# A change to a kernel

A Trainium2 kernel in raw Bass. Each change is traced through the code before it is run; then its result is given, and at the end why.

## The inputs

From the reference program:

~~~python
D_MODEL = 1024
BATCH = 1
SEQ = 2048
DEPTH = 1
HEAD_DIM = 64
ATT_Q_HEADS = 6
ATT_KV_HEADS = 2
ATT_GROUP = ATT_Q_HEADS // ATT_KV_HEADS
RET_HEADS = 6
POOL_WIDTH = D_MODEL - (ATT_Q_HEADS + RET_HEADS) * HEAD_DIM
POOL_WINDOWS = (2, 4, 8, 16)
POOL_GROUPS = len(POOL_WINDOWS)
POOL_GROUP_WIDTH = POOL_WIDTH // POOL_GROUPS
WINDOW = 128
BLOCK = 128
RET_CHUNK = 128
N_BUCKETS = 32
MAX_DISTANCE = 128
D_FF = 4 * D_MODEL
RMS_EPS = 1e-6
ROPE_BASE = 10000.0
NEG_INF = -1e30
ATT_Q_W = ATT_Q_HEADS * HEAD_DIM
ATT_KV_W = ATT_KV_HEADS * HEAD_DIM
RET_W = RET_HEADS * HEAD_DIM
IN_SIZES = (ATT_Q_W, ATT_KV_W, ATT_KV_W, RET_W, RET_W, RET_W, RET_W, POOL_WIDTH)
IN_WIDTH = sum(IN_SIZES)
SPLIT_POINTS = tuple(int(v) for v in np.cumsum(IN_SIZES)[:-1])
MIX_WIDTH = ATT_Q_W + RET_W + POOL_WIDTH
kernel_name = "hybrid_swa_retention_pool_block"
_drawn_inputs = setup_inputs
def setup_inputs(seed: int = 0) -> dict:
    key = jax.random.key(seed)
    ks = jax.random.split(key, 12)
    f32 = jnp.float32
    nrm = lambda k, s: jax.random.normal(k, s, dtype=f32)
    return {
        "x": nrm(ks[0], (BATCH, SEQ, D_MODEL)),
        "attn_norm_g": 1.0 + 0.1 * nrm(ks[1], (DEPTH, D_MODEL)),
        "w_in": nrm(ks[2], (DEPTH, D_MODEL, IN_WIDTH)) * D_MODEL ** -0.5,
        "attn_sinks": 0.5 * nrm(ks[3], (DEPTH, ATT_Q_HEADS)),
        "rel_bias": 0.5 * nrm(ks[4], (N_BUCKETS, ATT_Q_HEADS)),
        "pool_w": nrm(ks[5], (DEPTH, POOL_GROUPS, POOL_GROUP_WIDTH, POOL_GROUP_WIDTH)) * POOL_GROUP_WIDTH ** -0.5,
        "pool_scale": 1.0 + 0.1 * nrm(ks[6], (DEPTH, POOL_WIDTH)),
        "w_out": nrm(ks[7], (DEPTH, MIX_WIDTH, D_MODEL)) * MIX_WIDTH ** -0.5,
        "mlp_norm_g": 1.0 + 0.1 * nrm(ks[8], (DEPTH, D_MODEL)),
        "w_up": nrm(ks[9], (DEPTH, D_MODEL, D_FF)) * D_MODEL ** -0.5,
        "w_down": nrm(ks[10], (DEPTH, D_FF, D_MODEL)) * D_FF ** -0.5,
        "final_norm_g": 1.0 + 0.1 * nrm(ks[11], (D_MODEL,)),
    }
def setup_inputs(seed=0):
    import zlib
    import numpy as np
    out = dict(_drawn_inputs(seed))
    spreads = {}
    factors = {'attn_sinks': 8.0}
    for name, (base, spread) in spreads.items():
        noise = np.random.default_rng([zlib.crc32(name.encode()), seed]).standard_normal(out[name].shape)
        drawn = base * np.exp(spread * noise) if base else spread * noise
        out[name] = __import__('jax').numpy.asarray(drawn.astype(out[name].dtype))
    for name, factor in factors.items():
        out[name] = (out[name] * factor).astype(out[name].dtype)
    return out
~~~

## The kernel

This version passes the check below. Parts that the changes do not touch are left out, as marked.

~~~python
from contextlib import ExitStack
import numpy as np
import concourse.bass as bass
from concourse import mybir
P = 128
D = 1024
SEQ = 2048
HEAD = 64
NQH, NKV, NRET = 6, 2, 6
GROUP = NQH // NKV
POOLW = 256
WINDOWS = (2, 4, 8, 16)
# ... lines 13 to 18 left out
C = D // P
QT = 512
NQ = SEQ // QT
NB = QT // P
HT = 1024
NH = SEQ // HT
HB = HT // P
RING = 6
STAGE = 3
NU = 27
NG = FF // (2 * P)
TABW = 2 * NB * HEAD + 32
PADW = 16
# ... lines 32 to 43 left out
T_GROUP, T_UP1, T_OA, T_OR, NT = 6, 22, 23, 31, 39
# ... lines 45 to 50 left out
SLOT = [3, 4, 5, 0, 1, 2] + 2 * [3, 4, 5, 0, 1, 2] + [4, 5, 3, 0, 1, 2, 4, 5, 0]
M_SLOT = (0, 1, 3, 2)
def slot_owner(u):
    same = [v for v in range(min(u, NU)) if SLOT[v] == SLOT[u % NU]]
    if same:
        return True, same[-1]
    return False, max(v for v in range(NU) if SLOT[v] == SLOT[u])
class Events:
    def __init__(self, sem, per, by=1):
        self.sem, self.per, self.by = sem, per, by
# ... lines 61 to 63 left out
    def now(self, r, i):
        return r * (self.per * self.by) + (self.per + i + 1) * self.by
    def before(self, r, i):
        return r * (self.per * self.by) + (i + 1) * self.by
def build(nc, x, wmix, wmlp, cst, tab, onehot, gmix, gmlp, gfin, sinks, rel_bias, pool_w, pool_scale, out):
    x2_dram = nc.dram_tensor("x2_dram", (SEQ, D), F32).ap()
    rows_dram = nc.dram_tensor("bias_rows_dram", (NQH, P * 384), F32).ap()
    with ExitStack() as ctx:
# ... lines 72 to 77 left out
        ring_hi = sb("ring_hi", [P, RING, 1024], F32R)
        ring_lo = sb("ring_lo", [P, RING, 1024], F32R)
# ... lines 80 to 92 left out
        with ExitStack() as mem:
# ... lines 94 to 99 left out
            hT_hi = ms("hT_hi", [P, C, QT], F32R)
            hT_lo = ms("hT_lo", [P, C, QT], F32R)
# ... lines 102 to 148 left out
        with ExitStack() as mem:
# ... lines 150 to 154 left out
            h2T_hi = ml("h2T_hi", [P, C, HT], F32R)
            h2T_lo = ml("h2T_lo", [P, C, HT], F32R)
# ... lines 157 to 161 left out
        bank = [ps(f"bank{i}") for i in range(8)]
        dense = bank[0:3]
        S0, S1, T0, T1, OB = bank[3], bank[4], bank[5], bank[6], bank[7]
        up_bank = bank[4:8]
        down_bank = bank[0:4]
# ... lines 167 to 190 left out
        wlo_done = Events(sem("wlo_done"), NU)
        tile_done = Events(sem("tile_done"), NT)
        z_evac = Events(sem("z_evac"), T_OA)
        x2_evac = Events(sem("x2_evac"), NT - T_OA)
# ... lines 195 to 198 left out
        sc_done = Events(sem("sc_done"), 16)
        max_done = Events(sem("max_done"), 8)
        nmax_done = Events(sem("nmax_done"), 8)
        sde_done = Events(sem("sde_done"), 8)
        exp_done = Events(sem("exp_done"), 32)
        den_done = Events(sem("den_done"), 8)
        rinv_done = Events(sem("rinv_done"), 8)
        pn_done = Events(sem("pn_done"), 24)
        ptr_done = Events(sem("ptr_done"), 8)
        pt_evac = Events(sem("pt_evac"), 16)
        o_done = Events(sem("o_done"), 8)
        yAhi_done = Events(sem("yAhi_done"), 8)
        yAlo_done = Events(sem("yAlo_done"), 8)
        rotA_done = Events(sem("rotA_done"), 4)
        rotB_done = Events(sem("rotB_done"), 8)
        qk_done = Events(sem("qk_done"), 4)
        kz_done = Events(sem("kz_done"), 4)
        qktr_done = Events(sem("qktr_done"), 8)
        qkT_evac = Events(sem("qkT_evac"), 8)
        rs_done = Events(sem("rs_done"), 8)
        pm_done = Events(sem("pm_done"), 8)
        ro_done = Events(sem("ro_done"), 4)
        ru_done = Events(sem("ru_done"), 4)
        rg_done = Events(sem("rg_done"), 4)
        R_done = Events(sem("R_done"), 8)
        osb_done = Events(sem("osb_done"), 4)
        sqr_done = Events(sem("sqr_done"), 4)
        th_done = Events(sem("th_done"), 4)
        ss6_done = Events(sem("ss6_done"), 4)
        v6_done = Events(sem("v6_done"), 8)
        r6_done = Events(sem("r6_done"), 4)
        s6_done = Events(sem("s6_done"), 4)
        gate_done = Events(sem("gate_done"), 4)
        ya_done = Events(sem("ya_done"), 4)
        y_done = Events(sem("y_done"), 4)
        ytr_done = Events(sem("ytr_done"), 4)
        yRhi_done = Events(sem("yRhi_done"), 4)
        yRlo_done = Events(sem("yRlo_done"), 4)
        win_done = Events(sem("win_done"), 6)
        pool16_done = Events(sem("pool16_done"), 8)
        pooled_done = Events(sem("pooled_done"), 4)
        mix_done = Events(sem("mix_done"), 2)
        yPhi_done = Events(sem("yPhi_done"), 2)
        yPlo_done = Events(sem("yPlo_done"), 2)
        fg_full = sem("fg_full")
        gain2_full = sem("gain2_full")
        m_x_full = [Events(sem(f"m_x_full{b}"), 1, 16) for b in range(HB)]
        m_out = [Events(sem(f"m_out{b}"), 1, 16) for b in range(HB)]
        m_st_full = [Events(sem(f"m_st_full{s}"), 2, 16) for s in range(2)]
        sq2_done = Events(sem("sq2_done"), NB)
        var2_done = Events(sem("var2_done"), NB)
        rstd2_done = Events(sem("rstd2_done"), NB)
        m_raw = [Events(sem(f"m_raw{k}"), 2, 16) for k in range(4)]
        m_sq = Events(sem("m_sq"), HB)
        m_var = Events(sem("m_var"), HB)
        m_rstd = Events(sem("m_rstd"), HB)
        m_xn = Events(sem("m_xn"), HB)
        m_xtr = Events(sem("m_xtr"), 2 * HB)
        m_xhi = Events(sem("m_xhi"), 2 * HB)
        m_xlo = Events(sem("m_xlo"), 2 * HB)
        m_whi = Events(sem("m_whi"), 4)
        m_wlo = Events(sem("m_wlo"), 4)
        m_up = Events(sem("m_up"), 4)
        m_relu = Events(sem("m_relu"), 4)
        m_rsq = Events(sem("m_rsq"), 4)
        m_uhi = Events(sem("m_uhi"), 4)
        m_ulo = Events(sem("m_ulo"), 4)
        m_down = Events(sem("m_down"), 16)
        m_acc = Events(sem("m_acc"), 16)
# ... lines 268 to 275 stand in the diff
        zeta = small[:, 0:6]
        xi2 = small[:, 6:12]
        xih = small[:, 12:18]
        invw = small[:, 18:20]
        def kz_view(b):
            return zt[:, b, 384:768]
        def osb_view(b):
            return zt[:, b, 0:384]
        def cos_of(b):
            return tabs[:, b * HEAD:(b + 1) * HEAD]
        def sin_of(b):
            return tabs[:, NB * HEAD + b * HEAD:NB * HEAD + (b + 1) * HEAD]
        def icnt_of(cc):
            return tabs[:, 2 * NB * HEAD + 16 * cc:2 * NB * HEAD + 16 * cc + 16]
        block = ctx.enter_context(nc.Block())
        @block.sync
        def _(sp):
            for e in m_out:
                sp.sem_inc(e.sem, e.primed)
            for e in [tab_full, *x_full, *st_full, *m_x_full, *m_raw]:
                sp.sem_inc(e.sem, e.primed)
            for e in m_st_full:
                sp.sem_inc(e.sem, 16)
            sp.dma_start(xn[:, 0, :], x[0:P, :]).then_inc(x_full[0].sem, 16)
            sp.dma_start(oneh, onehot).then_inc(s_rel, 16)
            sp.wait_ge(s_init, 1)
            sp.dma_start(relb[0:NBUCKET, :], rel_bias).then_inc(s_rel, 16)
            sp.dma_start(mhalf[:, :], cview("mhalf")).then_inc(s_ident, 16)
            sp.dma_start(epsc[:, :], cview("eps")).then_inc(s_ident, 16)
            sp.dma_start(ident[:, :], cview("ident")).then_inc(s_ident, 16)
            sp.dma_start(grow[:, :], gmix.to_broadcast([P, D])).then_inc(s_gain, 16)
            for b in range(1, NB):
                sp.dma_start(xn[:, b, :], x[b * P:(b + 1) * P, :]).then_inc(x_full[b].sem, 16)
            for u in range(STAGE):
                sp.dma_start(stage[:, u, :], wmix[u]).then_inc(st_full[u].sem, 16)
            sp.dma_start(cmask[:, :], cview("mask")).then_inc(s_const, 16)
            sp.dma_start(gch[:, :], cview("gchunk")).then_inc(s_const, 16)
            sp.dma_start(small[:, 0:20], cst[:, CST["zeta"][0]:CST["invw"][1]]).then_inc(s_const, 16)
            sp.dma_start(sinkb[:, :], sinks.to_broadcast([P, NQH])).then_inc(s_const, 16)
            sp.dma_start(pscale[:, :], pool_scale).then_inc(s_const, 16)
            sp.wait_ge(s_pm, 1)
            for g in range(4):
                a = HEAD * (g % 2)
                sp.dma_start(poolw[a:a + HEAD, g // 2, a:a + HEAD], pool_w[g]).then_inc(s_const, 16)
            sp.wait_ge(s_brow, NQH)
            sp.dma_start(rows_dram.rearrange("h (p m) -> p h m", m=384), rrow).then_inc(s_rowst, 16)
            sp.wait_ge(s_rowst, 16)
            for h in range(NQH):
                src = rows_dram[h:h + 1, P - 1:P - 1 + P * 383].rearrange("a (p m) -> (a p) m", m=383)
                sp.dma_start(bias[:, h, :], src[:, 0:2 * P]).then_inc(s_bias, 16)
            def mixer_loads(q, last):
                sp.wait_ge(qk_done.sem, qk_done.before(q, 3))
                sp.wait_ge(pool16_done.sem, pool16_done.before(q, 7))
                sp.dma_start(tabs[:, :], tab[bass.ds(q * P, P), :]).then_inc(tab_full.sem, 16)
                def load_weights(u):
                    sp.wait_ge(wlo_done.sem, wlo_done.now(q, u - STAGE))
                    sp.dma_start(stage[:, u % STAGE, :], wmix[u % NU]).then_inc(st_full[u % STAGE].sem, 16)
                for u in range(STAGE, NU if last else NU + 1):
                    load_weights(u)
                if last:
                    sp.wait_ge(xn_done.sem, xn_done.now(q, NB - 1))
                    sp.dma_start(grow[:, :], gmlp.to_broadcast([P, D])).then_inc(gain2_full, 16)
                for b in range(NB):
                    if b == 3 and not last:
                        load_weights(NU + 1)
                        load_weights(NU + 2)
                    if b < 3:
                        sp.wait_ge(tile_done.sem, tile_done.now(q, T_OR - 1))
                    else:
# ... lines 345 to 353 left out
            sp.wait_ge(wlo_done.sem, wlo_done.now(NQ - 1, NU - 1))
# ... lines 355 to 407 left out
        def _(pool):
            for e in (wlo_done, rstd_done, rstd2_done, var2_done, m_rstd, var_done, m_var, rotB_done, kz_done,
# ... lines 410 to 421 left out
            def split_lo(q, u):
                pool.wait_ge(whi_done.sem, whi_done.now(q, u))
                if u == 26:
                    pool.wait_ge(wlo_done.sem, wlo_done.now(q, 25))
                s = SLOT[u % NU]
                pool.tensor_tensor(ring_lo[:, s, :], stage[:, u % STAGE, :], ring_hi[:, s, :].bitcast(F32),
                                   ALU.subtract).then_inc(wlo_done.sem, 1)
# ... lines 429 to 440 left out
            def rot_b(q, b):
# ... lines 442 to 451 left out
                dst = qk2[:, b % 2, :].rearrange("p (h i two) -> p h i two", h=12, two=2)
                sn = sin_of(b).rearrange("p (a i two) -> p a i two", a=1, two=2)
                for e in range(2):
                    pool.tensor_tensor(dst[:, :, :, e], src[:, :, :, 1 - e],
# ... lines 456 to 474 left out
            def windows(q, cc):
# ... lines 476 to 482 left out
                for n, step in enumerate((1, 2) if cc == 0 else (1, 2, 4, 8)):
                    dst = win_a if n % 2 == 0 else win_b
# ... lines 485 to 487 left out
                    pool.tensor_tensor(dst[:, lo:PADW + QT], src[:, lo:PADW + QT],
                                       src[:, lo - step:PADW + QT - step], ALU.add).then_inc(win_done.sem, 1)
                    src = dst
# ... lines 491 to 537 left out
            def m_split_lo(G, u):
                pool.wait_ge(m_whi.sem, m_whi.now(G, u))
                pool.tensor_tensor(ring_lo[:, M_SLOT[u], :], stage[:, u % 2, :], ring_hi[:, M_SLOT[u], :].bitcast(F32),
                                   ALU.subtract).then_inc(m_wlo.sem, 1)
            for u in (2, 3):
                pool.wait_ge(m_whi.sem, m_whi.before(0, u))
                pool.tensor_tensor(ring_lo[:, M_SLOT[u], :], stage[:, u % 2, :], ring_hi[:, M_SLOT[u], :].bitcast(F32),
# ... lines 545 to 557 left out
        def _(act):
# ... lines 559 to 562 left out
            def split_hi(q, u):
                act.wait_ge(st_full[u % STAGE].sem, st_full[u % STAGE].now(q, u // STAGE))
                same, owner = slot_owner(u)
                if same:
                    act.wait_ge(tile_done.sem, tile_done.now(q, last_tile_of_unit(owner)))
                    act.wait_ge(wlo_done.sem, wlo_done.now(q, owner))
                else:
                    act.wait_ge(tile_done.sem, tile_done.before(q, last_tile_of_unit(owner)))
                act.activation(ring_hi[:, SLOT[u % NU], :], stage[:, u % STAGE, :], ACT.Copy).then_inc(whi_done.sem, 1)
# ... lines 572 to 575 left out
            def square_x(q, n):
# ... lines 577 to 580 left out
                elif n == NB:
                    act.wait_ge(sq2_done.sem, sq2_done.before(q, NB - 1))
                    act.wait_ge(sq_done.sem, sq_done.now(q, n - 1))
                elif n:
# ... lines 585 to 598 left out
            def x_hi(q, b):
                for j in range(2):
                    n = 2 * b + j
                    act.wait_ge(xtr_done.sem, xtr_done.now(q, n))
                    if n == 0:
                        act.wait_ge(tile_done.sem, tile_done.before(q, NT - 1))
                    act.activation(hT_hi[:, 4 * j:4 * j + 4, b * P:(b + 1) * P],
                                   norm_bank(b, j)[:, :].rearrange("p (c t) -> p c t", c=4), ACT.Copy).then_inc(xhi_done.sem, 1)
            def evac_T(q, t):
                act.wait_ge(tile_done.sem, tile_done.now(q, t))
                src = dense[t % 3][:, :]
                if t < 3:
                    dst = qT[:, t, :]
                elif t == 3:
                    act.wait_ge(carried.sem, carried.now(q, 0))
                    dst = kT[:, P:P + QT]
                elif t == 4:
                    act.wait_ge(mix_done.sem, mix_done.before(q, 1))
                    dst = vT[:, :]
                else:
                    act.wait_ge(carried.sem, carried.now(q, 2))
                    dst = up[:, 0 if t == 5 else 1, PADW:PADW + QT]
                act.activation(dst, src, ACT.Copy).then_inc(z_evac.sem, 1)
            def evac_G(q, t):
                act.wait_ge(tile_done.sem, tile_done.now(q, T_GROUP + t))
                g, b = t // 4, t % 4
                act.activation(zt[:, b, 384 * g:384 * g + 384], dense[(T_GROUP + t) % 3][:, 0:384],
# ... lines 626 to 643 left out
            def yA_high(q, i):
                b, g = i // 2, i % 2
                act.wait_ge(o_done.sem, o_done.now(q, i))
                if i == 0:
                    act.wait_ge(tile_done.sem, tile_done.before(q, T_OR - 1))
# ... lines 649 to 671 left out
            def yR_high(q, b):
                act.wait_ge(ytr_done.sem, ytr_done.now(q, b))
                act.activation(hT_hi[:, 0:3, b * P:(b + 1) * P], T0[:, 0:384].rearrange("p (c t) -> p c t", c=3),
                               ACT.Copy).then_inc(yRhi_done.sem, 1)
            def yP_high(q, cc):
                act.wait_ge(mix_done.sem, mix_done.now(q, cc))
                act.activation(hT_hi[:, 3 + cc, :], T1[:, :], ACT.Copy, scale=pscale[:, cc:cc + 1]).then_inc(yPhi_done.sem, 1)
# ... lines 679 to 750 left out
            def m_first_split(u):
                act.wait_ge(m_st_full[u % 2].sem, m_st_full[u % 2].before(0, 1))
                act.activation(ring_hi[:, M_SLOT[u], :], stage[:, u % 2, :], ACT.Copy).then_inc(m_whi.sem, 1)
            def m_split_hi(G, u):
# ... lines 755 to 757 left out
                else:
                    act.wait_ge(m_up.sem, m_up.now(G, u))
                act.activation(ring_hi[:, M_SLOT[u], :], stage[:, u % 2, :], ACT.Copy).then_inc(m_whi.sem, 1)
            def m_hi(h, b):
                for j in range(2):
                    act.wait_ge(m_xtr.sem, m_xtr.now(h, 2 * b + j))
                    act.activation(h2T_hi[:, 4 * j:4 * j + 4, b * P:(b + 1) * P],
                                   m_norm_bank(b, j)[:, :].rearrange("p (c t) -> p c t", c=4), ACT.Copy).then_inc(m_xhi.sem, 1)
            def up_relu(G, t):
                act.wait_ge(m_up.sem, m_up.now(G, t))
# ... lines 768 to 771 left out
                act.activation(relu[:, t % 2, :], up_bank[t][:, :], ACT.Relu).then_inc(m_relu.sem, 1)
# ... lines 773 to 778 left out
            def mlp_group_act(G, first=None, last=None):
                m_split_hi(G, 0)
                m_split_hi(G, 1)
                for t in range(4):
                    up_relu(G, t)
                    up_high(G, t)
                    if first is not None and t < 2:
                        m_hi(first, NB + 2 * t)
                        m_hi(first, NB + 2 * t + 1)
# ... lines 788 to 790 left out
                if last is not None:
                    for b in range(HB):
                        m_final_square(last, b)
            act.wait_ge(tile_done.sem, tile_done.now(NQ - 1, NT - 1))
            m_first_split(2)
            for h in range(NH):
# ... lines 797 to 802 left out
                mlp_group_act(h * NG, first=h)
# ... lines 804 to 807 left out
        def _(dve):
            for e in (carried, xn_done, xlo_done, m_xlo, x2_evac, sc_done, max_done, nmax_done, sde_done, den_done, rinv_done, pn_done,
# ... lines 810 to 819 left out
            def x_lo(q, b):
                for j in range(2):
                    dve.wait_ge(xhi_done.sem, xhi_done.now(q, 2 * b + j))
                    cols = slice(b * P, (b + 1) * P)
                    dve.tensor_tensor(hT_lo[:, 4 * j:4 * j + 4, cols], norm_bank(b, j)[:, :].rearrange("p (c t) -> p c t", c=4),
                                      hT_hi[:, 4 * j:4 * j + 4, cols].bitcast(F32), ALU.subtract).then_inc(xlo_done.sem, 1)
            def scores(q, i):
# ... lines 827 to 834 left out
                elif i >= 2:
# ... lines 836 to 906 left out
            def yR_low(q, b):
                dve.wait_ge(yRhi_done.sem, yRhi_done.now(q, b))
                dve.tensor_tensor(hT_lo[:, 0:3, b * P:(b + 1) * P], T0[:, 0:384].rearrange("p (c t) -> p c t", c=3),
                                  hT_hi[:, 0:3, b * P:(b + 1) * P].bitcast(F32), ALU.subtract).then_inc(yRlo_done.sem, 1)
# ... lines 911 to 937 left out
            def yP_low(q, cc):
                dve.wait_ge(yPhi_done.sem, yPhi_done.now(q, cc))
                dve.scalar_tensor_tensor(out=hT_lo[:, 3 + cc, :], in0=T1[:, :], scalar=pscale[:, cc:cc + 1],
                                         in1=hT_hi[:, 3 + cc, :].bitcast(F32), op0=ALU.mult, op1=ALU.subtract).then_inc(yPlo_done.sem, 1)
            def evac_x2(q, n):
                b, half = (n % 8) // 2, n % 2
                dve.wait_ge(tile_done.sem, tile_done.now(q, T_OA + n))
# ... lines 945 to 949 left out
                dve.tensor_tensor(v, dense[(T_OA + n) % 3][:, :], v, ALU.add).then_inc(x2_evac.sem, 1)
# ... lines 951 to 955 left out
            def split_lo_25(q):
                dve.wait_ge(whi_done.sem, whi_done.now(q, 25))
                dve.wait_ge(wlo_done.sem, wlo_done.now(q, 24))
                dve.tensor_tensor(ring_lo[:, SLOT[25], :], stage[:, 25 % STAGE, :], ring_hi[:, SLOT[25], :].bitcast(F32),
                                  ALU.subtract).then_inc(wlo_done.sem, 1)
# ... lines 961 to 1046 left out
            for h in range(NQH):
# ... lines 1048 to 1050 left out
                dve.tensor_copy(rrow[:, h, :], bank[h][:, 0:384]).then_inc(s_brow, 1)
# ... lines 1052 to 1059 left out
            def m_low(h, b):
                for j in range(2):
                    dve.wait_ge(m_xhi.sem, m_xhi.now(h, 2 * b + j))
                    cols = slice(b * P, (b + 1) * P)
                    dve.tensor_tensor(h2T_lo[:, 4 * j:4 * j + 4, cols], m_norm_bank(b, j)[:, :].rearrange("p (c t) -> p c t", c=4),
                                      h2T_hi[:, 4 * j:4 * j + 4, cols].bitcast(F32), ALU.subtract).then_inc(m_xlo.sem, 1)
# ... lines 1066 to 1078 left out
            def up_low(G, t):
                dve.wait_ge(m_uhi.sem, m_uhi.now(G, t))
                cols = slice(512 * (t // 2), 512 * (t // 2) + 512)
                dve.tensor_tensor(u_lo[:, t % 2, cols], rsq[:, t % 2, :], u_hi[:, t % 2, cols].bitcast(F32),
                                  ALU.subtract).then_inc(m_ulo.sem, 1)
            def mlp_group_dve(G, first=None, last=None):
                for t in range(4):
                    square(G, t)
                    up_low(G, t)
                    if first is not None and t < 2:
                        m_low(first, NB + 2 * t)
                        m_low(first, NB + 2 * t + 1)
                    if last is not None and last + 1 < NH:
                        m_norm(last + 1, t)
                for n in range(16):
# ... lines 1094 to 1096 left out
                    if first is not None and n % 2 == 0:
                        dve.wait_ge(m_x_full[b].sem, m_x_full[b].now(first, 0))
                    dve.wait_ge(m_acc.sem, m_acc.before(G, n))
                    dve.tensor_tensor(v, down_bank[n % 4][:, :], v, ALU.add).then_inc(m_acc.sem, 1)
                    if last is not None and n % 2 == 1 and b:
                        m_final(last, b - 1)
                if last is not None:
                    m_final(last, HB - 1)
            for h in range(NH):
# ... lines 1106 to 1109 left out
                mlp_group_dve(h * NG, first=h)
# ... lines 1111 to 1114 left out
        def _(pe):
            for e in (xtr_done, tile_done, vtr_done, s_done, ptr_done, o_done, qktr_done, rs_done, ro_done, ru_done,
                      ytr_done, mix_done, m_xtr, m_up, m_down):
# ... lines 1118 to 1120 left out
            for h in range(NQH):
                pe.matmul(bank[h][:, 0:384], relw[:, h, :], oneh, start=True, stop=True).then_inc(s_browmm, 1)
            pe.wait_ge(s_ident, 48)
            pe.wait_ge(s_brow, NQH)
            def three(dst, pairs, first=True, final=True):
                n = len(pairs)
                for k, (ah, al, bh, bl) in enumerate(pairs):
                    pe.matmul(dst, al, bh, start=(first and k == 0), stop=False)
                    pe.matmul(dst, ah, bl, start=False, stop=False)
                    last = pe.matmul(dst, ah, bh, start=False, stop=(final and k == n - 1))
                return last
            def free_bank(q, t):
                back = t - 3 if t >= 3 else t - 3 + NT
                ev, k = (z_evac, back) if back < T_OA else (x2_evac, back - T_OA)
                if t >= 3:
                    pe.wait_ge(ev.sem, ev.now(q, k))
                else:
                    pe.wait_ge(ev.sem, ev.before(q, k))
            def norm_transposes(q, b):
                pe.wait_ge(xn_done.sem, xn_done.now(q, b))
                for j in range(2):
                    if b == 0 and j == 0:
                        pe.wait_ge(yRlo_done.sem, yRlo_done.before(q, 3))
                    elif b == 0:
                        pe.wait_ge(qkT_evac.sem, qkT_evac.before(q, 7))
                    elif b == 1 and j == 0:
                        pe.wait_ge(R_done.sem, R_done.before(q, 7))
                    elif b == 1:
                        pe.wait_ge(pm_done.sem, pm_done.before(q, 7))
                    elif b == 2:
                        pe.wait_ge(x2_evac.sem, x2_evac.before(q, 14 + j))
                    elif j == 0:
                        pe.wait_ge(sqr_done.sem, sqr_done.before(q, 3))
                        pe.wait_ge(osb_done.sem, osb_done.before(q, 3))
                    else:
                        pe.wait_ge(xlo_done.sem, xlo_done.now(q, 0))
                    for c in range(4):
                        last = pe.transpose(norm_bank(b, j)[:, c * P:(c + 1) * P], xn[:, b, (4 * j + c) * P:(4 * j + c + 1) * P], ident[:, :])
                    last.then_inc(xtr_done.sem, 1)
            def proj_part(t, cols):
                s = SLOT[t if t < 6 else 18]
                wh = ring_hi[:, s, :].rearrange("p (c n) -> p c n", c=C)
                wl = ring_lo[:, s, :].rearrange("p (c n) -> p c n", c=C)
                return three(dense[t % 3][:, cols], [(wh[:, c, :], wl[:, c, :], hT_hi[:, c, cols], hT_lo[:, c, cols])
                                                     for c in range(C)])
            def proj_T(q, t):
                pe.wait_ge(wlo_done.sem, wlo_done.now(q, t if t < 6 else 18))
                free_bank(q, t)
                proj_part(t, slice(0, QT)).then_inc(tile_done.sem, 1)
            def proj_first(q, half):
                if half == 0:
                    pe.wait_ge(wlo_done.sem, wlo_done.now(q, 0))
                    free_bank(q, 0)
                pe.wait_ge(xlo_done.sem, xlo_done.now(q, 4 * half + 3))
                last = proj_part(0, slice(2 * P * half, 2 * P * (half + 1)))
                if half:
                    last.then_inc(tile_done.sem, 1)
            def proj_G(q, t):
                g, b = t // 4, t % 4
                s = SLOT[6 + 3 * g]
                if b == 0:
                    pe.wait_ge(wlo_done.sem, wlo_done.now(q, 6 + 3 * g + 2))
                free_bank(q, T_GROUP + t)
                wh = ring_hi[:, s:s + 3, :].rearrange("p s (c n) -> p c s n", c=C)
                wl = ring_lo[:, s:s + 3, :].rearrange("p s (c n) -> p c s n", c=C)
                tok = slice(b * P, (b + 1) * P)
                three(dense[(T_GROUP + t) % 3][:, 0:384].rearrange("p (s n) -> p s n", s=3),
                      [(hT_hi[:, c, tok], hT_lo[:, c, tok], wh[:, c], wl[:, c]) for c in range(C)]).then_inc(tile_done.sem, 1)
            def out_tile(q, n):
                b, half = (n % 8) // 2, n % 2
                tok, cols = slice(b * P, (b + 1) * P), slice(512 * half, 512 * half + 512)
                if n < 8:
                    pe.wait_ge(yAlo_done.sem, yAlo_done.now(q, 2 * b + 1))
                    srcs = [(yA_hi[:, m, tok], yA_lo[:, m, tok], 19 + m) for m in range(3)]
                else:
                    pe.wait_ge(yRlo_done.sem, yRlo_done.now(q, b))
                    pe.wait_ge(yPlo_done.sem, yPlo_done.now(q, 1))
                    srcs = [(hT_hi[:, m, tok], hT_lo[:, m, tok], 22 + m) for m in range(5)]
# ... lines 1199 to 1215 stand in the diff
                if i == 0:
                    pe.wait_ge(z_evac.sem, z_evac.now(q, 3))
                    pe.wait_ge(xlo_done.sem, xlo_done.now(q, 7))
                else:
                    pe.wait_ge(sc_done.sem, sc_done.now(q, 2 * i - 1))
                for h in range(3):
                    dst = S0[:, 256 * h:256 * h + 256] if h < 2 else S1[:, 0:256]
                    last = pe.matmul(dst, qT[a:a + HEAD, h, b * P:(b + 1) * P], kT[a:a + HEAD, b * P:(b + 2) * P],
                                     start=True, stop=True)
                last.then_inc(s_done.sem, 1)
            def att_transposes(q, i):
                k = i % 2
                pe.wait_ge(pn_done.sem, pn_done.now(q, 3 * i + 2))
                if i == 0:
                    pe.wait_ge(v_evac.sem, v_evac.now(q, 0))
                    pe.wait_ge(xlo_done.sem, xlo_done.now(q, 7))
                else:
                    pe.wait_ge(pt_evac.sem, pt_evac.now(q, 2 * i - 1))
                for half in range(2):
                    for h in range(3):
                        last = pe.transpose((T0, T1)[half][:, h * P:(h + 1) * P],
                                            sc[:, k, 256 * h + P * half:256 * h + P * half + P], ident[:, :])
                last.then_inc(ptr_done.sem, 1)
            def att_out(q, i):
                b, k = i // 2, i % 2
                pe.wait_ge(pt_evac.sem, pt_evac.now(q, 2 * i + 1))
                if i:
                    pe.wait_ge(yAlo_done.sem, yAlo_done.now(q, i - 1))
                else:
                    pe.wait_ge(sqr_done.sem, sqr_done.before(q, 3))
                    pe.wait_ge(osb_done.sem, osb_done.before(q, 3))
                    pe.wait_ge(v_evac.sem, v_evac.now(q, 0))
                for half in range(2):
                    last = pe.matmul(OB[:, 0:384], vtok[:, b + half, :], pt[:, k, 384 * half:384 * half + 384],
                                     start=(half == 0), stop=(half == 1))
                last.then_inc(o_done.sem, 1)
            def qk_transposes(q, b):
                pe.wait_ge(qk_done.sem, qk_done.now(q, b))
                if b == 0:
                    pe.wait_ge(pt_evac.sem, pt_evac.now(q, 15))
                elif b == 1:
                    pe.wait_ge(qkT_evac.sem, qkT_evac.now(q, 1))
                else:
                    pe.wait_ge(yRlo_done.sem, yRlo_done.now(q, b - 2))
                    pe.wait_ge(yPlo_done.sem, yPlo_done.now(q, b - 2))
                for k in range(2):
                    for c in range(3):
                        last = pe.transpose((T0, T1)[k][:, c * P:(c + 1) * P], qk2[:, b % 2, 384 * k + c * P:384 * k + (c + 1) * P], ident[:, :])
                    last.then_inc(qktr_done.sem, 1)
            def ret_scores(q, b):
                pe.wait_ge(qkT_evac.sem, qkT_evac.now(q, 2 * b + 1))
                if b:
                    pe.wait_ge(R_done.sem, R_done.now(q, 2 * b - 1))
                    pe.wait_ge(pm_done.sem, pm_done.now(q, 2 * b - 1))
                else:
                    pe.wait_ge(sc_done.sem, sc_done.now(q, 15))
                for h in range(6):
                    a, c = HEAD * (h % 2), h // 2
                    last = pe.matmul((S0, S1)[h % 2][:, P * c:P * c + P],
                                     qkT[a:a + HEAD, 384 + c * P:384 + (c + 1) * P], qkT[a:a + HEAD, c * P:(c + 1) * P],
                                     start=True, stop=True)
                    if c == 2:
                        last.then_inc(rs_done.sem, 1)
            def ret_outs(q, b):
                pe.wait_ge(pm_done.sem, pm_done.now(q, 2 * b + 1))
                if b:
                    pe.wait_ge(R_done.sem, R_done.now(q, 2 * b - 1))
                    pe.wait_ge(sqr_done.sem, sqr_done.now(q, b - 1))
                else:
                    pe.wait_ge(R_done.sem, R_done.before(q, 7))
                    pe.wait_ge(yAlo_done.sem, yAlo_done.now(q, 7))
                for c in range(3):
                    for h in (2 * c, 2 * c + 1):
                        pe.matmul(OB[:, h * HEAD:(h + 1) * HEAD], Pm[:, (3 * (h % 2) + c) * P:(3 * (h % 2) + c + 1) * P],
                                         zt[:, b, 768 + h * HEAD:768 + (h + 1) * HEAD], start=(h % 2 == 0), stop=False,
                                  skip_group_check=True)
                    last = pe.matmul(OB[:, c * P:(c + 1) * P], qkT[:, c * P:(c + 1) * P], R[:, c * P:(c + 1) * P],
                                     start=False, stop=True, skip_group_check=True)
                last.then_inc(ro_done.sem, 1)
                pe.wait_ge(kz_done.sem, kz_done.now(q, b))
                for c in range(3):
                    last = pe.matmul(S0[:, c * P:(c + 1) * P], kz_view(b)[:, c * P:(c + 1) * P],
                                     zt[:, b, 768 + c * P:768 + (c + 1) * P], start=True, stop=True)
                last.then_inc(ru_done.sem, 1)
            def y_transposes(q, b):
                pe.wait_ge(y_done.sem, y_done.now(q, b))
                pe.wait_ge(qkT_evac.sem, qkT_evac.now(q, 2 * min(b + 1, 3) + 1))
                if b == 3:
                    pe.wait_ge(yRlo_done.sem, yRlo_done.now(q, 2))
                for c in range(3):
                    last = pe.transpose(T0[:, c * P:(c + 1) * P], yv[:, c * P:(c + 1) * P], ident[:, :])
                last.then_inc(ytr_done.sem, 1)
            def pool_mix(q, cc):
                pe.wait_ge(pooled_done.sem, pooled_done.now(q, 2 * cc + 1))
                pe.wait_ge(pool16_done.sem, pool16_done.now(q, 4 * cc + 3))
                pe.wait_ge(qkT_evac.sem, qkT_evac.now(q, 3 + 2 * cc))
                pe.matmul(T1[:, :], poolw[:, cc, :], pooled[:, :], start=True, stop=True).then_inc(mix_done.sem, 1)
            def mixer_pe(q):
                norm_transposes(q, 0)
                norm_transposes(q, 1)
                norm_transposes(q, 2)
                norm_transposes(q, 3)
                proj_first(q, 0)
                proj_first(q, 1)
                for t in range(1, 5):
                    proj_T(q, t)
                att_scores(q, 0)
                proj_T(q, 5)
                pe.wait_ge(z_evac.sem, z_evac.now(q, 4))
                for b in range(NB):
                    last = pe.transpose(T0[:, b * P:(b + 1) * P], vT[:, b * P:(b + 1) * P], ident[:, :])
                last.then_inc(vtr_done.sem, 1)
                for i in range(8):
                    proj_G(q, 2 * i)
                    if i:
                        att_out(q, i - 1)
                    if i < 7:
                        att_scores(q, i + 1)
                    proj_G(q, 2 * i + 1)
                    att_transposes(q, i)
                proj_T(q, T_UP1)
                att_out(q, 7)
                qk_transposes(q, 0)
                out_tile(q, 0)
                out_tile(q, 1)
                ret_scores(q, 0)
                out_tile(q, 2)
                ret_outs(q, 0)
                qk_transposes(q, 1)
                out_tile(q, 3)
                out_tile(q, 4)
                ret_scores(q, 1)
                pool_mix(q, 0)
                y_transposes(q, 0)
                out_tile(q, 5)
                ret_outs(q, 1)
                qk_transposes(q, 2)
# ... lines 1353 to 1361 stand in the diff
                ret_scores(q, 3)
                y_transposes(q, 2)
                out_tile(q, 10)
                ret_outs(q, 3)
                out_tile(q, 11)
                out_tile(q, 12)
                y_transposes(q, 3)
                for n in range(13, 16):
                    out_tile(q, n)
            with pe.Fori(0, NQ - 1) as q:
                mixer_pe(q)
            mixer_pe(NQ - 1)
            def m_transposes(h, b):
                pe.wait_ge(m_xn.sem, m_xn.now(h, b))
                if b == 0 and h == 0:
# ... lines 1377 to 1387 stand in the diff
                    last.then_inc(m_xtr.sem, 1)
            def mlp_group_pe(G, first=None):
                for t in range(4):
# ... lines 1391 to 1404 stand in the diff
                for n in range(16):
                    b, cols = n // 2, slice(512 * (n % 2), 512 * (n % 2) + 512)
                    tok = slice(b * P, (b + 1) * P)
                    if n == 0:
                        pe.wait_ge(m_wlo.sem, m_wlo.now(G, 1))
                        pe.wait_ge(m_ulo.sem, m_ulo.now(G, 1))
                    if n == 8:
                        pe.wait_ge(m_ulo.sem, m_ulo.now(G, 3))
                    if n >= 4:
                        pe.wait_ge(m_acc.sem, m_acc.now(G, n - 4))
                    else:
                        pe.wait_ge(m_acc.sem, m_acc.before(G, n + 12))
                    three(down_bank[n % 4][:, :], [(u_hi[:, k, tok], u_lo[:, k, tok], ring_hi[:, M_SLOT[k], cols],
                                                    ring_lo[:, M_SLOT[k], cols]) for k in range(2)]).then_inc(m_down.sem, 1)
            for h in range(NH):
                for b in range(NB):
                    m_transposes(h, b)
                mlp_group_pe(h * NG, first=h)
                with pe.Fori(1, NG) as g:
                    mlp_group_pe(h * NG + g)
def shape_constants():
    f8 = np.float64
    gamma = 1.0 - 2.0 ** (-5.0 - np.arange(NRET, dtype=f8))
    idx = np.arange(P, dtype=f8)
    c = np.zeros((P, CSTW), np.float32)
    def put(name, v):
        c[:, CST[name][0]:CST[name][1]] = v
    put("ident", np.eye(P))
    mask = np.where(idx[None, None, :] >= idx[:, None, None], gamma[None, :, None] ** -(idx[:, None, None] + 1) * SCALE, 0.0)
    put("mask", np.concatenate([mask[:, 0::2], mask[:, 1::2]], axis=1).reshape(P, -1))
    head = 2 * np.arange(3)[None, :] + (np.arange(P) >= HEAD)[:, None]
    put("gchunk", np.repeat(gamma[head] ** P, P, axis=1))
    put("zeta", SCALE * gamma[None, :] ** (P - 1 - idx[:, None]))
    xi = gamma[None, :] ** (idx[:, None] + 1)
    put("xi2", xi * xi / HEAD)
    put("xih", 0.5 * xi)
    w = np.array(WINDOWS, f8).reshape(2, 2)
    put("invw", np.repeat(1.0 / w.T, HEAD, axis=0))
    put("mhalf", -0.5)
    put("eps", EPS)
    inv = (np.float32(1.0) / (np.float32(10000.0) ** np.linspace(0.0, 1.0, HEAD // 2, dtype=np.float32))).astype(np.float32)
    ang = (np.arange(SEQ, dtype=np.float32)[:, None] * inv[None, :]).astype(f8)
    cos = np.repeat(np.cos(ang), 2, axis=1)
    sin = np.stack([-np.sin(ang), np.sin(ang)], axis=-1).reshape(SEQ, HEAD)
    t = np.zeros((NQ, P, TABW), np.float32)
    t[:, :, 0:NB * HEAD] = cos.reshape(NQ, NB, P, HEAD).transpose(0, 2, 1, 3).reshape(NQ, P, -1)
    t[:, :, NB * HEAD:2 * NB * HEAD] = sin.reshape(NQ, NB, P, HEAD).transpose(0, 2, 1, 3).reshape(NQ, P, -1)
    wp = np.repeat(w, HEAD, axis=1)
    for q in range(NQ):
        cnt = np.minimum(np.arange(PADW)[None, None, :] + 1 + q * QT, wp[:, :, None])
        t[q, :, 2 * NB * HEAD:] = (1.0 / cnt).transpose(1, 0, 2).reshape(P, 32)
    dist = P - (np.arange(384) - (P - 1))
    ok = (dist >= 0) & (dist < P)
    half = NBUCKET // 2
    n = np.maximum(dist, 0)
    large = half + (np.log(np.maximum(n, 1) / half) / np.log(MAXDIST / half) * (NBUCKET - half)).astype(np.int64)
    bucket = np.where(n < half, n, np.minimum(large, NBUCKET - 1))
    one = np.zeros((NBUCKET + 1, 384), np.float32)
    one[bucket[ok], np.arange(384)[ok]] = 1.0
    one[NBUCKET, ~ok] = NEG
    return c, t.reshape(NQ * P, TABW), one
def layout_mixer_weights(w_in, w_out):
    col = 0
    starts = []
    for size in (384, 128, 128, 384, 384, 384, 384, 256):
        starts.append(col)
        col += size
    qa, ka, va, qr, kr, vr, gr, up = starts
    head = [np.arange(h * HEAD, (h + 1) * HEAD) for h in range(NQH)]
    pair = [np.concatenate([head[c], head[c + GROUP]]) for c in range(GROUP)]
    cols = [qa + pair[c] for c in range(GROUP)]
    cols += [s + np.arange(P) for s in (ka, va, up)]
    cols += [s + c * P + np.arange(P) for s in (qr, kr, vr, gr) for c in range(3)]
    cols += [up + P + np.arange(P)]
    units = [w_in[:, k].reshape(C, P, P).transpose(1, 0, 2).reshape(P, C * P) for k in cols]
# ... lines 1480 to 1482 left out
def layout_mlp_weights(w_up, w_down):
    ups = [w_up[:, f * P:(f + 1) * P].reshape(C, P, P).transpose(1, 0, 2).reshape(P, C * P) for f in range(2 * NG)]
# ... lines 1485 to 1512 left out
~~~

## The check

Each version is built for the chip and then run in the instruction-level simulator with its race detector on. The run must end, and the outputs must be finite and agree with the reference within bounds. A version can fail by a data race, a semaphore race, a deadlock, NaN or inf, wrong values, a read of memory that it has not written, or a refusal by the build. The simulator fills memory that was never written with NaN and refuses most reads of bytes that still belong to an earlier tile.

## Change 1, to the kernel above

~~~diff
--- before.py
+++ after.py
@@ -268,8 +268,9 @@
         m_fin = Events(sem("m_fin"), HB)
         def norm_bank(b, j):
             return ((T0, T1), (S0, S1), (dense[1], dense[2]), (OB, T0))[b][j]
+        M_NORM_BANK = ((0, 1), (2, 3), (6, 7), (5, 0), (6, 7), (2, 3), (0, 1), (2, 3))
         def m_norm_bank(b, j):
-            return bank[(2 if b % 2 else 0 if b < NB else 6) + j]
+            return bank[M_NORM_BANK[b][j]]
         def cview(name):
             a, b = CST[name]
             return cst[:, a:b]
@@ -1199,17 +1200,21 @@
                 free_bank(q, T_OA + n)
                 dst = dense[(T_OA + n) % 3][:, :]
                 pairs = [(ah, al, ring_hi[:, SLOT[u], cols], ring_lo[:, SLOT[u], cols]) for ah, al, u in srcs]
-                if n != 8:
-                    if n == 0:
-                        pe.wait_ge(wlo_done.sem, wlo_done.now(q, 21))
-                    three(dst, pairs).then_inc(tile_done.sem, 1)
-                else:
+                if n == 0:
+                    pe.wait_ge(wlo_done.sem, wlo_done.now(q, 21))
+                if n == 8:
                     pe.wait_ge(wlo_done.sem, wlo_done.now(q, 24))
                     three(dst, pairs[0:3], final=False)
-                    pe.wait_ge(wlo_done.sem, wlo_done.now(q, 25))
-                    three(dst, pairs[3:4], first=False, final=False)
-                    pe.wait_ge(wlo_done.sem, wlo_done.now(q, 26))
-                    three(dst, pairs[4:5], first=False).then_inc(tile_done.sem, 1)
+                else:
+                    three(dst, pairs).then_inc(tile_done.sem, 1)
+            def out_tile_8_rest(q):
+                dst = dense[(T_OA + 8) % 3][:, :]
+                pairs = [(hT_hi[:, m, 0:P], hT_lo[:, m, 0:P], ring_hi[:, SLOT[22 + m], 0:512], ring_lo[:, SLOT[22 + m], 0:512])
+                         for m in (3, 4)]
+                pe.wait_ge(wlo_done.sem, wlo_done.now(q, 25))
+                three(dst, pairs[0:1], first=False, final=False)
+                pe.wait_ge(wlo_done.sem, wlo_done.now(q, 26))
+                three(dst, pairs[1:2], first=False).then_inc(tile_done.sem, 1)
             def att_scores(q, i):
                 b, g = i // 2, i % 2
                 a = HEAD * g
@@ -1353,9 +1358,10 @@
                 out_tile(q, 6)
                 pool_mix(q, 1)
                 out_tile(q, 7)
+                out_tile(q, 8)
                 ret_scores(q, 2)
                 y_transposes(q, 1)
-                out_tile(q, 8)
+                out_tile_8_rest(q)
                 ret_outs(q, 2)
                 qk_transposes(q, 3)
                 out_tile(q, 9)
@@ -1377,11 +1383,12 @@
                     pe.wait_ge(x2_evac.sem, x2_evac.now(NQ - 1, 15))
                 elif b < 2:
                     pe.wait_ge(m_acc.sem, m_acc.before(h * NG, 13 + 2 * b))
-                elif b == NB:
+                elif b == 2:
                     pe.wait_ge(m_relu.sem, m_relu.before(h * NG, 3))
-                else:
-                    pe.wait_ge(m_xlo.sem, m_xlo.now(h, 2 * b - 3))
                 for j in range(2):
+                    users = [2 * a + k for a in range(b) for k in range(2) if M_NORM_BANK[a][k] == M_NORM_BANK[b][j]]
+                    if users:
+                        pe.wait_ge(m_xlo.sem, m_xlo.now(h, users[-1]))
                     for c in range(4):
                         last = pe.transpose(m_norm_bank(b, j)[:, c * P:(c + 1) * P],
                                             xn[:, b % NB, (4 * j + c) * P:(4 * j + c + 1) * P], ident[:, :])
@@ -1391,14 +1398,19 @@
                     pe.wait_ge(m_relu.sem, m_relu.before(G, t))
                     if t < 2:
                         pe.wait_ge(m_wlo.sem, m_wlo.before(G, 2 + t))
-                    if first is not None and t % 2 == 0:
-                        pe.wait_ge(m_xlo.sem, m_xlo.now(first, 4 * t + 7))
-                    cols = slice(512 * (t // 2), 512 * (t // 2) + 512)
                     s = M_SLOT[2 + t % 2]
                     wh = ring_hi[:, s, :].rearrange("p (c n) -> p c n", c=C)
                     wl = ring_lo[:, s, :].rearrange("p (c n) -> p c n", c=C)
-                    three(up_bank[t][:, :], [(wh[:, c, :], wl[:, c, :], h2T_hi[:, c, cols], h2T_lo[:, c, cols])
-                                             for c in range(C)]).then_inc(m_up.sem, 1)
+                    parts = 2 if first is not None and t % 2 == 0 else 1
+                    for part in range(parts):
+                        if parts == 2:
+                            pe.wait_ge(m_xlo.sem, m_xlo.now(first, 4 * t + 4 * part + 3))
+                        width = 512 // parts
+                        dst = slice(width * part, width * (part + 1))
+                        cols = slice(512 * (t // 2) + width * part, 512 * (t // 2) + width * (part + 1))
+                        last = three(up_bank[t][:, dst], [(wh[:, c, :], wl[:, c, :], h2T_hi[:, c, cols], h2T_lo[:, c, cols])
+                                                          for c in range(C)])
+                    last.then_inc(m_up.sem, 1)
                     if first is not None and t < 2:
                         m_transposes(first, NB + 2 * t)
                         m_transposes(first, NB + 2 * t + 1)
~~~

### Trace

1. The diff, hunk by hunk.
 - `M_NORM_BANK` remaps the MLP transposes. Block 2 moves to banks 6,7, block 3 to 5,0 and block 6 to 0,1.
 - `out_tile(q, 8)` now issues only pairs 0 to 2 with `final=False`. `out_tile_8_rest` adds pairs 3 and 4 and the `tile_done` increment.
 - `mixer_pe` calls `out_tile(q, 8)` before `ret_scores(q, 2)` and the rest after `y_transposes(q, 1)`.
 - `m_transposes` moves the `m_relu` wait from b=4 to b=2 and derives `m_xlo` waits from earlier users of a bank.
 - `mlp_group_pe` splits up tiles 0 and 2 of a first group into two 256-column parts.

2. Split accumulation of tile 8. The bank is `dense[(T_OA + 8) % 3]` = 31 % 3 = bank 1 in both functions. Could anything write bank 1 between the halves? `ret_scores` writes S0 and S1 (banks 3, 4), and `y_transposes` writes T0 (bank 5). By the Trainium skill's PSUM page, `first_mm` clears bits only in its own bank and quadrants, so the flags of bank 1 survive. The rest uses `first=False`, and its last matmul stops the group. That closes it.

3. Operands of the rest. For n=8, b=(8%8)//2=0 and half=0, so tok is 0:128 and cols 0:512. The rest names `0:P`, `0:512`, units 25 and 26 and hT rows 3 and 4. These equal pairs[3:5]. No product is lost or doubled.

4. Count of `tile_done`. The partial call adds nothing, neither `ret_scores` nor `y_transposes` touches `tile_done`, and the rest adds one before `out_tile(q, 9)`. Event 31 still means a finished tile 8, so `evac_x2(q, 8)` cannot read the partial sum.

5. Waits moved earlier: can PE now block itself? `out_tile(q, 8)` needs x2_evac 5 (t=31, back=28, k=5), yRlo 0, yPlo 1 and wlo 24.
 - yRlo 0 was already awaited by `qk_transposes(q, 2)`.
 - Tile 5 is issued earlier, and `pool_mix(q, 1)` stands before `out_tile(q, 7)`.
 - Unit 24 takes slot 4, whose previous holder is unit 18, read last by tile 22. That tile is long past.
 - Units 25 and 26 reuse slots 5 and 0 from units 19 and 21, read until tile 30 (`out_tile` 7). Neither needs tile 8, and their waits stay in the rest.

 So the printed producers need nothing issued after the new position.

6. The remaining question is queue order on ScalarE and VectorE. If `yR_high(q, 1)`, or mask work for `ret_scores(q, 2)`, preceded `yP_high(q, 1)`, `yP_low(q, 1)` or `evac_x2(q, 5)` on its queue, PE would wait for ever. The calling sequences are in left-out lines. PE order puts `pool_mix(q, 1)` ahead of both `ret_scores(q, 2)` and `y_transposes(q, 1)`. A consumer order following that is free of a cycle, but the printed lines do not prove it.

7. New banks at h=0. Block 2 writes 6 and 7, and its `m_relu.before(0, 3)` is met by priming, so the mixer's readers must be ordered otherwise.
 - T1 (6): its last reader is `yP_low(q, 1)`, and PE waits yPlo 1 in every tile from n=8 on.
 - T0 (5), written by block 3: its last reader is `yR_low(q, 3)`, and tiles 14 and 15 wait yRlo 3.
 - OB (7): its last readers are tracked by `osb_done` and `sqr_done`. `y_transposes(q, 3)` waits y_done 3, the end of the gated normalisation. The steps between are left out, but the event names make that result depend on both.

 Blocks 0 and 1 keep banks 0 to 3 and their old waits.

8. New banks at h=1. `m_relu.before(NG, 3)` is 4·NG+4. The last earlier group reaches `now(NG-1, 3)` = 4(NG-1)+8, the same value. It covers relu 1, 2 and 3, hence banks 5, 6 and 7. Block 3 follows on the same PE queue, so bank 5 needs no wait of its own. The `m_relu` wait that b=4 lost is covered by b=2's, since up tiles 2 and 3 come only later.

9. Derived `users` waits:
 - b=3: j=0 none; bank 0 after event 0.
 - b=4: banks 6,7 after events 4,5.
 - b=5: banks 2,3 after 2,3.
 - b=6: bank 0 after 7 (block 3, j=1); bank 1 after 1.
 - b=7: banks 2,3 after 10,11.

 Each is the last reader of that bank, since `m_low` follows `m_hi` through `m_xhi`. ScalarE and VectorE call the same `m_norm_bank`, so writers and readers agree.

10. Matmuls reusing these banks. Up tile 0 part 1 waits m_xlo 4·0+4+3=7, so up tile 1 may overwrite bank 5 (event 6). Up tile 2 part 0 waits 11, which covers events 8 and 9 in banks 6 and 7; part 1 waits 15. Down tiles in banks 0 to 3 follow that wait, so blocks 6 and 7 (events 12 to 15) have been read out.

11. Column parts. Tile 0 reads 0:256 after event 3 (blocks 0,1) and 256:512 after event 7. Tile 2 reads 512:768 after 11 and 768:1024 after 15. Tiles 1 and 3 keep 512 columns. Destinations are 0:256 and 256:512 of one bank. Does the second part's `start=True` harm the first? It clears bits, not data, and the first part is complete by then. `m_up` is incremented on the final matmul alone, and matmuls complete in program order, so relu sees both halves.

12. Cycle in the first group? Block 7 needs event 11. `m_hi(first, 5)` follows up tile 0's relu and `up_high`, and `m_low(first, 5)` follows `up_low(G, 0)`. Up tile 0 and block 5's transposes are already issued, and tile 1 precedes block 6. Nothing in that chain needs block 7. Tile 2 part 1 needs event 15, from `m_low(first, 7)` after `up_low(G, 1)`, which needs only tile 1. No cycle.

13. Weighing: banks, counts, columns and flags all close. The riskiest new access is `out_tile(q, 8)` waiting on yPlo 1 ahead of `ret_scores(q, 2)`; `pool_mix(q, 1)` stands before it, and the residual doubt is a deadlock through an unseen queue order. The riskiest bank reuse is block 3 in bank 5, closed by tile 0's wait for event 7. The version is expected to pass.

Verdict before the run: it passes the check (chance of passing: 80 in 100).

### Result

The version passed the check.

## Why change 1 passed

A near version failed with a data race:

~~~text
PsumBankConflict: PSUM bank conflict (core 0): Activation READ(bank6) and the earlier PE WRITE(bank6) both use PSUM bank 6, partitions 0-31, and nothing orders them: the earlier instruction is PE instruction #4167 and engine Activation is only synchronized with PE instructions through #4146.
Prior Instruction I-7092 :  PE Matmult out=[dt.float32@bank6_set:[[512, 128], [1, 256]]] in=[dt.float32r@h2T_lo_set+5632:[[8192, 128], [1, 256]], dt.float32r@ring_hi_set+3712:[[6144, 128], [1, 128]]] start_tensor_calc=False stop_tensor_calc=False tile_size=(128, 128) tile_position=(0, 0) 
[cut]
~~~

From that version to this one:

~~~diff
--- before.py
+++ after.py
@@ -269,5 +269,5 @@
         def norm_bank(b, j):
             return ((T0, T1), (S0, S1), (dense[1], dense[2]), (OB, T0))[b][j]
-        M_NORM_BANK = ((0, 1), (2, 3), (6, 7), (5, 0), (6, 7), (2, 3), (0, 1), (6, 7))
+        M_NORM_BANK = ((0, 1), (2, 3), (6, 7), (5, 0), (6, 7), (2, 3), (0, 1), (2, 3))
         def m_norm_bank(b, j):
             return bank[M_NORM_BANK[b][j]]
~~~

The place that could most easily have broken is the split of up tile 2 in a first group. `mlp_group_pe` issues `m_transposes(first, NB + 2 * t + 1)` for block 7 after up tile 1 and block 6's transposes, with no matmul tile between it and up tile 2. Part 0 of up tile 2 then waits only `m_xlo.now(first, 4 * t + 4 * part + 3)`, event 11, while block 7's two halves are events 14 and 15. Part 0 therefore may not write a bank that holds block 7.

Up tile 2 writes `up_bank[2]`, bank 6. This version's table puts block 7 in `(2, 3)`. Banks 2 and 3 are next written by down tiles, after part 1's wait for event 15.

The near version had `(6, 7)` there. Its message shows a PE write of bank 6, 256 columns wide, with `h2T_lo_set+5632`; 5632 = 5·1024 + 512, which is part 0 of tile 2 at c=5. Of the Activation reads of bank 6 near it, those of blocks 2 and 4 are covered by the wait for event 11 and the relu of tile 2 waits for `m_up`; that leaves `m_hi` on block 7, synchronized only through PE #4146. PE could thus overwrite transposes not yet copied out.

The rule that decides comes from the message, and the Trainium skill's PSUM page agrees: two engines on one bank and quadrant need an order, whatever the address.

On a chip. No chip run of this version is shown, and a pass in the simulator leaves that open.

The trace in hindsight. Step 10 decided it: "Up tile 2 part 0 waits 11, which covers events 8 and 9 in banks 6 and 7; part 1 waits 15". With step 9's placing of block 7 in banks 2 and 3, that separates events 14 and 15 from part 0's write.

One line of step 7 is false: `yP_low(q, 1)` is not the last reader of T1, since `qk_transposes(q, 3)` writes T1 again after `pool_mix(q, 1)` and its evacuation, `qkT_evac` event 7, reads it. The step's conclusion stands, because `ret_scores(q, 3)` makes PE wait for that event before block 2 is written.

Step 6 rested on left-out ScalarE and VectorE sequences, and step 7 inferred the OB ordering from event names. The run settles both in the simulator: no deadlock and no race there. Step 13 named the reuse of bank 5 as riskiest among banks; the near run shows block 7's bank against part 0's earlier wait was the narrower place.

To carry over. When a matmul into a PSUM bank is split so that its first part starts on a weaker wait, check that this wait covers every pending read of that bank, including tiles transposed there just before.
